# Moving the layer-0 FFN scale modulation chunks into the output-projection phase, with new temporaries for the modulation dot products

A Trainium2 kernel in Tile, reviewed for correctness before it was run.

## The reference

~~~python
import math
import jax, jax.numpy as jnp
from jax import lax
import numpy as np
D_MODEL = 1024
BATCH = 1
SEQ = 512
DEPTH = 2
GRID_W = 64
CTX_LEN = 256
HEAD_DIM = 64
MIX_WIDTH = D_MODEL
NA_WIDTH = MIX_WIDTH // 4
NA_HEADS = NA_WIDTH // HEAD_DIM
NA_WIN_ROWS = 8
NA_WIN_COLS = 16
SSD_WIDTH = MIX_WIDTH // 2
SSD_HEADDIM = 64
SSD_HEADS = SSD_WIDTH // SSD_HEADDIM
SSD_GROUPS = 2
SSD_HEADS_PER_GROUP = SSD_HEADS // SSD_GROUPS
SSD_STATE = 128
SSD_CONV = 5
SSD_CHUNK = 128
SSD_CONV_CH = SSD_WIDTH + 2 * SSD_GROUPS * SSD_STATE
GQA_WIDTH = MIX_WIDTH - NA_WIDTH - SSD_WIDTH
GQA_Q_HEADS = GQA_WIDTH // HEAD_DIM
GQA_KV_HEADS = GQA_Q_HEADS // 2
GQA_REP = GQA_Q_HEADS // GQA_KV_HEADS
Q_BLOCK = 128
ROPE_THETA = 10000.0
ROPE_PAIRS = HEAD_DIM // 4
NA_IN = 3 * NA_WIDTH
SSD_IN = SSD_WIDTH + SSD_CONV_CH + 2 * SSD_HEADS
GQA_IN = GQA_WIDTH + 2 * GQA_KV_HEADS * HEAD_DIM
IN_WIDTH = NA_IN + SSD_IN + GQA_IN
FFN_HIDDEN = -(-(8 * D_MODEL) // (3 * 256)) * 256
EPS = 1e-6
kernel_name = 'hybrid_na_ssd_gqa_dit_block'
def rms_norm(x, w):
    xf = x.astype(jnp.float32)
    y = xf * lax.rsqrt(jnp.mean(xf * xf, axis=-1, keepdims=True) + EPS)
    return y.astype(x.dtype) * w
def axial_rope(x, rows, cols):
    freqs = ROPE_THETA ** (-jnp.arange(ROPE_PAIRS, dtype=jnp.float32) / ROPE_PAIRS)
    def rotate(xh, pos):
        ang = pos[:, None] * freqs[None, :]
        ang = jnp.concatenate([ang, ang], axis=-1)[None, :, None, :]
        cos = jnp.cos(ang).astype(xh.dtype)
        sin = jnp.sin(ang).astype(xh.dtype)
        x1, x2 = jnp.split(xh, 2, axis=-1)
        return xh * cos + jnp.concatenate([-x2, x1], axis=-1) * sin
    half = HEAD_DIM // 2
    return jnp.concatenate([rotate(x[..., :half], rows), rotate(x[..., half:], cols)], axis=-1)
def gqa_softmax_attention(q, k, v):
    s = jnp.einsum('bqgrd,bkgd->bgrqk', q, k) * (HEAD_DIM ** -0.5)
    p = jax.nn.softmax(s.astype(jnp.float32), axis=-1).astype(v.dtype)
    return jnp.einsum('bgrqk,bkgd->bqgrd', p, v)
def neighbourhood_attention(u, u_c, rpb, ctx_out):
    b, l, _ = u.shape
    lc = u_c.shape[1]
    rows = l // GRID_W
    wh = min(NA_WIN_ROWS, rows)
    q, k, v = [t.reshape(b, rows, GRID_W, NA_HEADS, HEAD_DIM) for t in jnp.split(u, 3, axis=-1)]
    qc, kc, vc = [t.reshape(b, lc, NA_HEADS, HEAD_DIM) for t in jnp.split(u_c, 3, axis=-1)]
    scale = HEAD_DIM ** -0.5
    r = jnp.arange(rows)
    col = jnp.arange(GRID_W)
    r_start = jnp.clip(r - wh // 2, 0, rows - wh)
    rows_idx = r_start[:, None] + jnp.arange(wh)[None, :]
    c_start = jnp.clip(col - NA_WIN_COLS // 2, 0, GRID_W - NA_WIN_COLS)
    in_win = (col[None, :] >= c_start[:, None]) & (col[None, :] < c_start[:, None] + NA_WIN_COLS)
    dr = rows_idx - r[:, None] + NA_WIN_ROWS - 1
    dc = jnp.clip(col[None, :] - col[:, None] + NA_WIN_COLS - 1, 0, 2 * NA_WIN_COLS - 2)
    bias = rpb[:, dr[:, None, :, None], dc[None, :, None, :]].transpose(1, 0, 2, 3, 4)
    kb = k[:, rows_idx]
    vb = v[:, rows_idx]
    s_win = jnp.einsum('brqhd,brswhd->brhqsw', q, kb) * scale + bias[None]
    s_win = jnp.where(in_win[:, None, :], s_win, -jnp.inf)
    s_ctx = jnp.einsum('brqhd,bkhd->brhqk', q, kc) * scale
    n_win = wh * GRID_W
    s = jnp.concatenate([s_win.reshape(b, rows, NA_HEADS, GRID_W, n_win), s_ctx], axis=-1)
    p = jax.nn.softmax(s.astype(jnp.float32), axis=-1).astype(v.dtype)
    p_win = p[..., :n_win].reshape(b, rows, NA_HEADS, GRID_W, wh, GRID_W)
    p_ctx = p[..., n_win:]
    y = jnp.einsum('brhqsw,brswhd->brqhd', p_win, vb) + jnp.einsum('brhqk,bkhd->brqhd', p_ctx, vc)
    y = y.reshape(b, l, NA_WIDTH)
    y_c = None
    if ctx_out:
        y_c = gqa_softmax_attention(qc[:, :, :, None, :], kc, vc).reshape(b, lc, NA_WIDTH)
    return y, y_c
def depthwise_conv(x, w, bias):
    y = lax.conv_general_dilated(x, w[:, None, :], window_strides=(1,),
                                 padding=[(SSD_CONV // 2, SSD_CONV // 2)],
                                 dimension_numbers=('NWC', 'WIO', 'NWC'),
                                 feature_group_count=x.shape[-1])
    return y + bias
def ssd_scan(xs, dt, a, bm, cm, h0):
    b, l, h, p = xs.shape
    n = bm.shape[-1]
    nc = l // SSD_CHUNK
    xr = (xs * dt[..., None]).reshape(b, nc, SSD_CHUNK, h, p)
    br = bm.reshape(b, nc, SSD_CHUNK, h, n)
    cr = cm.reshape(b, nc, SSD_CHUNK, h, n)
    a_cum = jnp.cumsum((dt * a).reshape(b, nc, SSD_CHUNK, h), axis=2)
    seg = a_cum[:, :, :, None, :] - a_cum[:, :, None, :, :]
    causal = jnp.tril(jnp.ones((SSD_CHUNK, SSD_CHUNK), dtype=bool))[None, None, :, :, None]
    decay = jnp.exp(jnp.where(causal, seg, -jnp.inf))
    g = jnp.einsum('bcthn,bcshn->bctsh', cr, br) * decay
    y_diag = jnp.einsum('bctsh,bcshp->bcthp', g, xr)
    to_end = jnp.exp(a_cum[:, :, -1:, :] - a_cum)
    chunk_states = jnp.einsum('bcsh,bcshn,bcshp->bchpn', to_end, br, xr)
    chunk_decay = jnp.exp(a_cum[:, :, -1, :])
    def step(h_prev, inp):
        dec, st = inp
        return dec[:, :, None, None] * h_prev + st, h_prev
    h_final, h_enter = lax.scan(step, h0, (chunk_decay.transpose(1, 0, 2),
                                           chunk_states.transpose(1, 0, 2, 3, 4)))
    h_enter = h_enter.transpose(1, 0, 2, 3, 4)
    y_off = jnp.einsum('bcthn,bcth,bchpn->bcthp', cr, jnp.exp(a_cum), h_enter)
    return (y_diag + y_off).reshape(b, l, h, p), h_final
def ssd_mixer(u, u_c, conv_w, conv_b, dt_bias, a_log, d_skip, norm_w, ctx_out):
    f32 = jnp.float32
    a = -jnp.exp(a_log.astype(f32))
    def prep(v):
        b, l, _ = v.shape
        z, xbc, dt_raw = jnp.split(v, [SSD_WIDTH, SSD_WIDTH + SSD_CONV_CH], axis=-1)
        xbc = jax.nn.silu(depthwise_conv(xbc, conv_w, conv_b))
        xs, bm, cm = jnp.split(xbc, [SSD_WIDTH, SSD_WIDTH + SSD_GROUPS * SSD_STATE], axis=-1)
        xs = xs.reshape(b, l, SSD_HEADS, SSD_HEADDIM).astype(f32)
        bm = jnp.repeat(bm.reshape(b, l, SSD_GROUPS, SSD_STATE), SSD_HEADS_PER_GROUP, axis=2).astype(f32)
        cm = jnp.repeat(cm.reshape(b, l, SSD_GROUPS, SSD_STATE), SSD_HEADS_PER_GROUP, axis=2).astype(f32)
        dt = jax.nn.softplus(dt_raw.reshape(b, l, 2, SSD_HEADS).astype(f32) + dt_bias.astype(f32))
        return z, xs, bm, cm, dt
    def flip(t):
        return jnp.flip(t, axis=1)
    z, xs, bm, cm, dt = prep(u)
    zc, xsc, bmc, cmc, dtc = prep(u_c)
    h0 = jnp.zeros((u.shape[0], SSD_HEADS, SSD_HEADDIM, SSD_STATE), f32)
    yc_f, hc_f = ssd_scan(xsc, dtc[:, :, 0], a[0], bmc, cmc, h0)
    yc_b, hc_b = ssd_scan(flip(xsc), flip(dtc[:, :, 1]), a[1], flip(bmc), flip(cmc), h0)
    y_f, _ = ssd_scan(xs, dt[:, :, 0], a[0], bm, cm, hc_f)
    y_b, _ = ssd_scan(flip(xs), flip(dt[:, :, 1]), a[1], flip(bm), flip(cm), hc_b)
    def finish(yf, yb_flipped, xsd, zz):
        y = yf + flip(yb_flipped) + d_skip.astype(f32)[:, None] * xsd
        y = y.reshape(zz.shape).astype(zz.dtype) * jax.nn.silu(zz)
        return rms_norm(y, norm_w)
    y = finish(y_f, y_b, xs, z)
    y_c = finish(yc_f, yc_b, xsc, zc) if ctx_out else None
    return y, y_c
def gqa_attention(u, u_c, q_norm_w, k_norm_w, ctx_out):
    b, l, _ = u.shape
    lc = u_c.shape[1]
    kv_w = GQA_KV_HEADS * HEAD_DIM
    def prep(v, n):
        q, k, vv = jnp.split(v, [GQA_WIDTH, GQA_WIDTH + kv_w], axis=-1)
        q = rms_norm(q.reshape(b, n, GQA_Q_HEADS, HEAD_DIM), q_norm_w)
        k = rms_norm(k.reshape(b, n, GQA_KV_HEADS, HEAD_DIM), k_norm_w)
        return q, k, vv.reshape(b, n, GQA_KV_HEADS, HEAD_DIM)
    q, k, v = prep(u, l)
    qc, kc, vc = prep(u_c, lc)
    t = jnp.arange(l)
    rows = (t // GRID_W).astype(jnp.float32)
    cols = (t % GRID_W).astype(jnp.float32)
    q = axial_rope(q, rows, cols)
    k = axial_rope(k, rows, cols)
    k_all = jnp.concatenate([k, kc], axis=1)
    v_all = jnp.concatenate([v, vc], axis=1)
    nb = l // Q_BLOCK
    qb = q.reshape(b, nb, Q_BLOCK, GQA_KV_HEADS, GQA_REP, HEAD_DIM).transpose(1, 0, 2, 3, 4, 5)
    o = lax.map(lambda qi: gqa_softmax_attention(qi, k_all, v_all), qb)
    y = o.transpose(1, 0, 2, 3, 4, 5).reshape(b, l, GQA_WIDTH)
    y_c = None
    if ctx_out:
        qcg = qc.reshape(b, lc, GQA_KV_HEADS, GQA_REP, HEAD_DIM)
        y_c = gqa_softmax_attention(qcg, kc, vc).reshape(b, lc, GQA_WIDTH)
    return y, y_c
def swiglu(h, w_gate, w_up, w_down):
    return (jax.nn.silu(h @ w_gate) * (h @ w_up)) @ w_down
def setup_inputs(seed: int = 0) -> dict:
    key = jax.random.key(seed)
    ks = jax.random.split(key, 26)
    f32 = jnp.float32
    L = DEPTH
    def nrm(k, shape, scale):
        return jax.random.normal(k, shape, f32) * scale
    dt0 = jnp.exp(jax.random.uniform(ks[12], (L, 2, SSD_HEADS), f32, math.log(1e-3), math.log(1e-1)))
    return {
        'x': nrm(ks[0], (BATCH, SEQ, D_MODEL), 1.0),
        'c': nrm(ks[1], (BATCH, D_MODEL), 1.0),
        'ctx': nrm(ks[2], (BATCH, CTX_LEN, D_MODEL), 1.0),
        'c_ctx': nrm(ks[3], (D_MODEL,), 1.0),
        'mod_w': nrm(ks[4], (L, D_MODEL, 6 * D_MODEL), 0.5 * D_MODEL ** -0.5),
        'mod_b': nrm(ks[5], (L, 6 * D_MODEL), 0.01),
        'norm_attn_w': 1.0 + nrm(ks[6], (L, D_MODEL), 0.05),
        'norm_ffn_w': 1.0 + nrm(ks[7], (L, D_MODEL), 0.05),
        'w_in': nrm(ks[8], (L, D_MODEL, IN_WIDTH), D_MODEL ** -0.5),
        'na_rpb': nrm(ks[9], (L, NA_HEADS, 2 * NA_WIN_ROWS - 1, 2 * NA_WIN_COLS - 1), 0.1),
        'ssd_conv_w': nrm(ks[10], (L, SSD_CONV, SSD_CONV_CH), SSD_CONV ** -0.5),
        'ssd_conv_b': nrm(ks[11], (L, SSD_CONV_CH), 0.01),
        'ssd_dt_bias': dt0 + jnp.log(-jnp.expm1(-dt0)),
        'ssd_a_log': jnp.log(jax.random.uniform(ks[13], (L, 2, SSD_HEADS), f32, 1.0, 16.0)),
        'ssd_d': 1.0 + nrm(ks[14], (L, SSD_HEADS), 0.05),
        'ssd_norm_w': 1.0 + nrm(ks[15], (L, SSD_WIDTH), 0.05),
        'q_norm_w': 1.0 + nrm(ks[16], (L, HEAD_DIM), 0.05),
        'k_norm_w': 1.0 + nrm(ks[17], (L, HEAD_DIM), 0.05),
        'w_out': nrm(ks[18], (L, MIX_WIDTH, D_MODEL), MIX_WIDTH ** -0.5),
        'ffn_w_gate': nrm(ks[19], (L, D_MODEL, FFN_HIDDEN), D_MODEL ** -0.5),
        'ffn_w_up': nrm(ks[20], (L, D_MODEL, FFN_HIDDEN), D_MODEL ** -0.5),
        'ffn_w_down': nrm(ks[21], (L, FFN_HIDDEN, D_MODEL), FFN_HIDDEN ** -0.5),
        'final_norm_w': 1.0 + nrm(ks[22], (D_MODEL,), 0.05),
    }
def reference(x, c, ctx, c_ctx, mod_w, mod_b, norm_attn_w, norm_ffn_w, w_in, na_rpb,
              ssd_conv_w, ssd_conv_b, ssd_dt_bias, ssd_a_log, ssd_d, ssd_norm_w,
              q_norm_w, k_norm_w, w_out, ffn_w_gate, ffn_w_up, ffn_w_down, final_norm_w):
    cx = ctx
    splits = [NA_IN, NA_IN + SSD_IN]
    for i in range(DEPTH):
        ctx_out = i < DEPTH - 1
        mod = (jax.nn.silu(c) @ mod_w[i] + mod_b[i])[:, None, :]
        mod_c = (jax.nn.silu(c_ctx) @ mod_w[i] + mod_b[i])[None, None, :]
        sh_m, sc_m, g_m, sh_f, sc_f, g_f = jnp.split(mod, 6, axis=-1)
        csh_m, csc_m, cg_m, csh_f, csc_f, cg_f = jnp.split(mod_c, 6, axis=-1)
        h = rms_norm(x, norm_attn_w[i]) * (1.0 + sc_m) + sh_m
        hc = rms_norm(cx, norm_attn_w[i]) * (1.0 + csc_m) + csh_m
        ua, ub, ug = jnp.split(h @ w_in[i], splits, axis=-1)
        uca, ucb, ucg = jnp.split(hc @ w_in[i], splits, axis=-1)
        ya, yca = neighbourhood_attention(ua, uca, na_rpb[i], ctx_out)
        yb, ycb = ssd_mixer(ub, ucb, ssd_conv_w[i], ssd_conv_b[i], ssd_dt_bias[i], ssd_a_log[i],
                            ssd_d[i], ssd_norm_w[i], ctx_out)
        yg, ycg = gqa_attention(ug, ucg, q_norm_w[i], k_norm_w[i], ctx_out)
        x = x + g_m * (jnp.concatenate([ya, yb, yg], axis=-1) @ w_out[i])
        hf = rms_norm(x, norm_ffn_w[i]) * (1.0 + sc_f) + sh_f
        x = x + g_f * swiglu(hf, ffn_w_gate[i], ffn_w_up[i], ffn_w_down[i])
        if ctx_out:
            cx = cx + cg_m * (jnp.concatenate([yca, ycb, ycg], axis=-1) @ w_out[i])
            hcf = rms_norm(cx, norm_ffn_w[i]) * (1.0 + csc_f) + csh_f
            cx = cx + cg_f * swiglu(hcf, ffn_w_gate[i], ffn_w_up[i], ffn_w_down[i])
    return rms_norm(x, final_norm_w)
_drawn_inputs = setup_inputs
def setup_inputs(seed=0):
    import zlib
    import numpy as np
    out = dict(_drawn_inputs(seed))
    spreads = {}
    factors = {'mod_b': 3.386,
     'na_rpb': 35.344,
     'ssd_conv_b': 8.0,
     'ssd_d': 5.556,
     'ssd_norm_w': 3.674,
     'q_norm_w': 8.0,
     'k_norm_w': 8.0,
     'norm_ffn_w': 2.699}
    for name, (base, spread) in spreads.items():
        noise = np.random.default_rng([zlib.crc32(name.encode()), seed]).standard_normal(out[name].shape)
        drawn = base * np.exp(spread * noise) if base else spread * noise
        out[name] = __import__('jax').numpy.asarray(drawn.astype(out[name].dtype))
    for name, factor in factors.items():
        out[name] = (out[name] * factor).astype(out[name].dtype)
    return out
~~~

## The kernel before

This version passed the check below.

Parts that the change does not touch are left out, as marked.

~~~python
import math
from contextlib import ExitStack
import concourse.bass as bass
import concourse.tile as tile
from concourse import mybir
from concourse._compat import with_exitstack
F32 = mybir.dt.float32
F32R = mybir.dt.float32r
AF = mybir.ActivationFunctionType
ALU = mybir.AluOpType
AX = mybir.AxisListType
P = 128
D = 1024
KB = 8
NX = 512
NC = 256
NT = NX + NC
NHID = 22
EPS = 1e-6
L = 2
WK = [1, 0, 6, 7, 2, 3, 4, 5]
UCFG = [(0, 42, 0.5, 44, 22, 46, 47, 48), (0, 28, 0.5, 30, 0, 31, 32, 33)]
@with_exitstack
def hybrid_kernel(ctx: ExitStack, tc: tile.TileContext, a, out, dbg=None):
    nc = tc.nc
    dbg = dbg or {}
    cst = ctx.enter_context(tc.tile_pool(name="cst", bufs=1))
    sb = ctx.enter_context(tc.tile_pool(name="sb", bufs=1))
    ps = ctx.enter_context(tc.tile_pool(name="ps", bufs=1, space=bass.MemoryType.PSUM))
    dr = ctx.enter_context(tc.tile_pool(name="dr", bufs=1, space=bass.MemoryType.DRAM))
# ... lines 31 to 34 left out
    def T(pool, tag, bufs, shape, dt=F32):
        return pool.tile(shape, dt, tag=tag, bufs=bufs, name=nm(tag))
    XT = ["KA", "KA", "KB", "KB", "QN", "QN", "QN", "QN"]
    HT = ["HY"] * 4 + ["HS"] * 4 + ["HZ"] * 4 + ["PHA"] * 2 + ["PHB"] * 2
    GT = ["GV"] * 2 + ["GX"] * 4 + ["GB"] * 2 + ["GT"] * 2 + ["GC"] * 2 + ["GK", "GR", "GR", "GR"]
    BUFS = {t: (XT + HT + GT).count(t) for t in XT + HT + GT}
    BUFS.update(XFB=2, YO=1, HD=1)
    def slot(tag, dt=F32, shape=(P, NT)):
        return T(sb, tag, BUFS[tag], list(shape), dt)
    def ma(shape=(P, 776), dt=F32):
        return T(sb, "MA", 2, list(shape), dt)
    def mb(shape=(P, 776), dt=F32):
        return T(sb, "MB", 2, list(shape), dt)
    def mc(shape, dt=F32):
# ... lines 49 to 51 left out
    def sb_(shape=(P, 256), dt=F32):
        return T(sb, "SB", 2, list(shape), dt)
    def tiny(n):
        if n <= 16:
            return T(sb, "tiny", 14, [P, n])
        return T(sb, "tiny36", 5, [P, n]) if n <= 36 else T(sb, "tiny96", 4, [P, n])
    def ps_s():
        return T(ps, "S", 2, [P, 1024])
    def ps_t():
        return T(ps, "PT", 2, [P, 512])
    def ps_sm():
        return T(ps, "sm", 2, [P, 512])
    class Split:
        def __init__(self):
            self.t = [ps_t(), None]
        def __getitem__(self, idx):
            c0, c1 = idx[1].start, idx[1].stop
# ... lines 69 to 80 left out
    WB = {"wr": 2, "wh": 3, "wl": 3, "vh": 2, "vl": 2}
    V = nc.vector
    S = nc.scalar
    G = nc.gpsimd
    PE = nc.tensor
    POW = G
    c0 = cst.tile([P, 146], F32, name="c0", tag="c0")
# ... lines 88 to 91 left out
    ones = cst.tile([P, P], F32, name="ones", tag="ones")
    V.memset(ones, 1.0)
    mhalf = cst.tile([P, 64], F32, name="mhalf", tag="mhalf")
    V.memset(mhalf, -0.5)
    def load_consts():
        ncol = a["cpk1"].shape[1]
        c1 = cst.tile([P, ncol], F32, name="c1", tag="c1")
        nc.scalar.dma_start(c1, a["cpk1"])
        nrow = a["crow"].shape[1]
        c2 = cst.tile([P, nrow], F32, name="c2", tag="c2")
# ... lines 102 to 117 left out
        for l in range(L):
            V.tensor_scalar_mul(r["convw"][l], r["convw"][l], 0.5)
            V.tensor_scalar_mul(r["convb"][l], r["convb"][l], 0.5)
            V.tensor_scalar_mul(r["qnw"][l], r["qnw"][l], 0.125)
            S.activation(r["alog"][l], r["alog"][l], AF.Exp)
            V.tensor_scalar_mul(r["alog"][l], r["alog"][l], -1.0)
        return r
    cs = cst.tile([P, KB, 32], F32, name="cs", tag="cs")
    V.memset(cs, 0.0)
    sg0 = tiny(16)
    S.activation(sg0, cv, AF.Silu)
    V.tensor_copy(cs[:, :, 0:2], sg0.rearrange("p (k v) -> p k v", v=2))
    modT = [[None] * 12 for _ in range(L)]
    def mod_loads(l, c, tags):
        w, k = [], 0
        for tag in tags:
            if tag in ("wh", "wl"):
                wt, n = T(sb, tag, WB[tag], [P, 2, 512]), 2
            else:
                wt, n = T(sb, tag, BUFS[tag], [P, 1, 512]), 1
            src = a["mod_w"][k * P : (k + n) * P, c * 512 : (c + 1) * 512]
            nc.sync.dma_start(wt, src.rearrange("(k p) n -> p k n", p=P))
            w += [wt[:, i, :] for i in range(n)]
            k += n
        return w
    def mod_chunk(l, c, w):
        pm = ps_s()
        for k in range(KB):
            j = k % 4
            PE.matmul(
                pm[32 * j : 32 * j + 32, 0:512], lhsT=cs[:, k, :], rhs=w[k],
                start=(k < 4), stop=(k >= 4), tile_position=(0, 32 * j),
            )
        pt = pm[:, 0:8]
        ms = [sa() for _ in range(2)]
        for hf in range(2):
            V.tensor_copy(ms[hf], pm[:, hf * 256 : hf * 256 + 256])
        for i in range(4):
            o = (i % 2) * P
            PE.matmul(pt[:, 2 * i : 2 * i + 2], lhsT=ms[i // 2][:, o : o + P], rhs=sel, start=True, stop=True)
        m = cst.tile([P, 4, 2], F32, name=f"mod{l}_{c}", tag=f"mod{l}_{c}")
        V.tensor_tensor(
            m, pt.rearrange("p (s v) -> p s v", v=2),
            mod_b[l][:, 4 * c : 4 * c + 4].unsqueeze(2).to_broadcast([P, 4, 2]), ALU.add,
        )
        modT[l][c] = m
    def mod_rows():
        r = []
        for i, tag in enumerate(("XFB", "XFB", "YO", "HD")):
            t = T(sb, tag, BUFS[tag], [P, 512])
            x = (ma, mb)[i % 2]([P, 512])
            nc.sync.dma_start(x, a["cvec"][:, i * 512 : i * 512 + 512].to_broadcast([P, 512]))
            S.activation(t, x, AF.Tanh, scale=0.5)
            V.scalar_tensor_tensor(t, t, 1.0, x, ALU.add, ALU.mult)
            S.activation(t, t, AF.Copy, scale=0.5)
            r.append(t)
        return r
    def mod_dots(l, c, rows, ptile, aside):
        acc = tiny(16)
        for b in range(4):
            src = a["mod_wT"][l, 4 * c + b]
            if not aside:
                w = T(sb, "wr", 2, [P, 1024])
                nc.sync.dma_start(w, src)
            for hf in range(2):
                hs_ = slice(hf * 512, hf * 512 + 512)
                if aside:
                    wv = slot("QN")[:, 0:512]
                    nc.sync.dma_start(wv, src[:, hs_])
                else:
                    wv = w[:, hs_]
                for v in range(2):
                    o = 8 * hf + 2 * b + v
                    x, p_ = rows[2 * v + hf], ptile() if v == 0 else wv
                    if aside:
                        G.tensor_tensor(out=p_, in0=wv, in1=x, op=ALU.mult)
                        S.activation(p_, p_, AF.Copy, accum_out=acc[:, o : o + 1])
                    else:
                        V.tensor_tensor_reduce(
                            out=p_, in0=wv, in1=x, scale=1.0, scalar=0.0, op0=ALU.mult, op1=ALU.add,
                            accum_out=acc[:, o : o + 1],
                        )
            if b < 3:
                yield
        V.tensor_tensor(acc[:, 0:8], acc[:, 0:8], acc[:, 8:16], ALU.add)
        m = cst.tile([P, 4, 2], F32, name=f"mod{l}_{c}", tag=f"mod{l}_{c}")
        V.tensor_tensor(
            m, acc[:, 0:8].rearrange("p (s v) -> p s v", v=2),
            mod_b[l][:, 4 * c : 4 * c + 4].unsqueeze(2).to_broadcast([P, 4, 2]), ALU.add,
        )
        modT[l][c] = m
        yield
    def mod_ap(l, which, d, v):
        return modT[l][which * 2 + d // 4][:, d % 4, v : v + 1]
    def scale_tiles(l, which, nw):
        res = []
        for i in range(2):
            c = which * 2 + i
            t = cst.tile([P, 4, 2], F32, name=f"sc{l}_{c}", tag=f"sc{l}_{c}")
            V.scalar_tensor_tensor(
                t, modT[l][c], 1.0, nw[:, 4 * i : 4 * i + 4].unsqueeze(2).to_broadcast([P, 4, 2]),
                ALU.add, ALU.mult,
            )
            res.append(t)
        return res
    def rsqrt_small(ssq, n, inv):
        v = tiny(n)
        V.tensor_scalar(out=v, in0=ssq, scalar1=inv, scalar2=EPS, op0=ALU.mult, op1=ALU.add)
        return rsqrt(v, n)
    def rsqrt(v, n):
        y = tiny(n)
        POW.tensor_tensor(out=y, in0=v, in1=mhalf[:, 0:n], op=ALU.pow)
        t = tiny(n)
        V.scalar_tensor_tensor(t, y, -0.5, y, ALU.mult, ALU.mult)
        V.tensor_tensor(t, t, v, ALU.mult)
        r = tiny(n)
        V.scalar_tensor_tensor(r, t, 1.5, y, ALU.add, ALU.mult)
        return r
# ... lines 236 to 256 left out
    def make_h(l, xT, h, pbs, part, shi, sc):
        v, c0, c1 = part
        n = c1 - c0
        for d in range(KB):
            aside = d in (2, 4, 6)
            t1 = (mb if aside else ma)([P, NX])[:, 0:n]
            hi, lo = h[0][d][:, c0:c1], h[1][d][:, c0:c1]
            s_ = sc[d // 4][:, d % 4, v : v + 1]
# ... lines 265 to 279 left out
    def proj_ws(pt, wh, wl, xh, xl, nk, segs, ks=None):
        order = ks or list(range(nk))
        for k in order:
            w0 = wh[:, k * P : (k + 1) * P]
            w1 = wl[:, k * P : (k + 1) * P]
            for i, (w, xx) in enumerate(((w0, xh[k]), (w0, xl[k]), (w1, xh[k]))):
                for c0, c1 in segs:
                    ins = PE.matmul(
                        pt[:, c0:c1], lhsT=w, rhs=xx[:, c0:c1],
                        start=(k == (0 if len(order) == 1 else order[0]) and i == 0),
                        stop=(k == (nk - 1 if len(order) == 1 else order[-1]) and i == 2),
                    )
        return ins.ins
    def proj_as(pt, ws, n, kper, xh, xl, t):
        for k in range(KB):
# ... lines 295 to 297 left out
            for i, (s, w) in enumerate(((h0, wh), (h0, wl), (l0, wh))):
                PE.matmul(
                    pt[:, 0:n], lhsT=s, rhs=w[:, o : o + n],
                    start=(k == 0 and i == 0), stop=(k == KB - 1 and i == 2),
                )
    def load_half(dst, src, r0, half, n):
        nc.sync.dma_start(dst[64 * half : 64 * half + 64, 0:n].bitcast(F32), src[r0 : r0 + 64, 0:n])
    def prep_q(src, r0, n):
        Q = slot("QN", F32R)
# ... lines 307 to 309 left out
    def prep_k(src, r0):
        r = []
        for i in range(2):
            K = slot("KA" if i == 0 else "KB", F32R)
# ... lines 314 to 317 left out
    def attn(V2, xk, kts, qcols, bias, yout):
# ... lines 319 to 323 left out
        def scores(qk, j, qi):
# ... lines 325 to 327 left out
            for i, K in enumerate((K1, K2)):
# ... lines 329 to 332 left out
                PE.matmul(st[:, 512:768], lhsT=Q[:, q0 : q0 + P], rhs=K[:, 512:768], start=(i == 0), stop=(i == 1))
            m = ms[j, qi] = tiny(8)
            if bias is not None:
                if j not in t2:
                    t2[j] = bias(j)
                V.tensor_tensor_reduce(
# ... lines 339 to 354 left out
        def transposes(j, qi):
            t_ = ph[j, qi] = slot("PH" + "AB"[j], F32, (P, 6, P))
            for i in range(ng):
                n = min(3, nkt - 3 * i)
                pt = ps_t()
                for k in range(n):
                    kk = 3 * i + k
# ... lines 362 to 377 left out
        return [
            (lambda qk, j=j, qi=qi: scores(qk, j, qi), lambda j=j, qi=qi: normalise(j, qi),
             lambda j=j, qi=qi: transposes(j, qi), (lambda qi=qi: values(qi)) if j else None, j,
             (lambda j=j: t2.update({j: bias(j)})) if bias is not None and qi == 0 else None)
            for j in range(2) for qi in range(2)
        ]
    xT = [slot(t) for t in XT]
    ssq0 = tiny(12)
    def load_tok(tb):
        src = a["x"][tb * P : (tb + 1) * P, :] if tb < 4 else a["ctx"][(tb - 4) * P : (tb - 3) * P, :]
        for hf in range(2):
            pt = (ps_t if hf == 0 else ps_sm)()
            xin = (ma if hf == 0 else mb)([P, 512])
            nc.sync.dma_start(xin, src[:, hf * 512 : hf * 512 + 512])
            for i in range(4):
# ... lines 393 to 403 left out
    C = load_consts()
# ... lines 405 to 416 left out
    mw = [mod_loads(0, 1, ["wh", "wl", "XFB", "XFB", "YO", "HD"]), mod_loads(0, 3, HT[4:8] + HT[12:16])]
    ssq1 = tiny(6)
    rstd = []
    for c0, c1 in ((0, 4), (4, 6)):
# ... lines 421 to 424 left out
    for l in range(L):
        last = l == L - 1
        ntok = NX if last else NT
        xsegs = [(0, NX)]
        asegs = [(0, NX), (NX, NT)]
        osegs = xsegs if last else asegs
        ntt = ntok // P
        xcp = [(0, 0, NX), (1, NX, NT)]
        tparts = [(0, 0, 256), (0, 256, NX)] if last else xcp
        sc1 = scale_tiles(l, 1, naw[l])
        hh, hl = h_tiles()
        for r_, part in zip(rstd, xcp):
            make_h(l, xT, (hh, hl), r_, part, 0, sc1)
        xsp = []
        def wblk(i):
            return load_w(a["w_blk"][l, i].rearrange("p k c -> p (k c)"), 1024)
        def spill(pt, n, name, scale, perm):
            if perm:
                hi, lo = ma([P, NT], F32R), mb([P, NT], F32R)
            else:
                hi, lo = (T(sb, "pr", 3, [P, NT], F32R) for _ in range(2))
            for c0, c1 in [(0, 512)] + ([(512, n)] if n > 512 else []):
                sv, hv, lv = pt[:, c0:c1], hi[:, c0:c1], lo[:, c0:c1]
                if perm and c0 == 0:
                    sv = sv.rearrange("p (r c) -> p c r", c=64)
                    hv, lv = (z.rearrange("p (c r) -> p c r", r=8) for z in (hv, lv))
                if scale == 1.0:
                    split(hv, lv, sv)
                else:
                    split(hv, lv, sv, scale)
            r = []
            for t in (hi, lo):
                d = dr.tile([P, NT], F32, name=nm(name), tag=nm(name))
                nc.scalar.dma_start(d[:, 0:n], t[:, 0:n].bitcast(F32))
                r.append(d)
            return r
        ws = [wblk(i) for i in range(2)]
        pts = [ps_s(), Split()]
        for seg in osegs:
            for k in range(KB):
                for w, pt in zip(ws, pts):
                    proj_ws(pt, w[0], w[1], hh, hl, KB, [seg], [k])
        for d in range(KB):
            t = dr.tile([P, NT], F32, name=nm("xsp"), tag=f"xsp{l}_{d}")
            nc.sync.dma_start(t[:, 0:ntok], xT[d][:, 0:ntok])
            xsp.append(t)
        nqk = [spill(pts[i], ntok, "nq", 0.125, True) for i in range(2)]
        md = iter(())
        if not last:
            rows = mod_rows()
            md = (
                0
                for c in range(4, 10)
                for _ in mod_dots(
                    0, c, rows, lambda: slot("KA")[:, 0:512], True
                )
            )
        step_md = lambda n: [next(md, None) for _ in range(n)]
        for i in range(2, 4):
            step_md(4)
            w = wblk(i)
            pt = ps_s()
            proj_ws(pt, w[0], w[1], hh, hl, KB, asegs)
            nqk.append(spill(pt, NT, "nk", 1.0, True))
        wv = [wblk(4 + b) for b in range(2)]
        wkv = []
        for i in range(3):
            k0, k1 = 3 * i, min(3 * i + 3, 8)
            src = a["w_kvdt"][l, :, k0:k1, :].rearrange("p k c -> p (k c)")
            wkv.append(load_w(src, (k1 - k0) * 272, "w" if i == 2 else "v"))
        Vn = []
        for b in range(2):
            step_md(4)
            w = wv[b]
            pt = ps_s()
            proj_ws(pt, w[0], w[1], hh, hl, KB, asegs)
            t = mb([P, NT])
            S.activation(
                t[:, 0:512].rearrange("p (c r) -> p c r", r=8), pt[:, 0:512].rearrange("p (r c) -> p c r", c=64),
                AF.Copy,
            )
            S.activation(t[:, 512:768], pt[:, 512:768], AF.Copy)
            vt = slot("GV", F32, (P, 6, P))
            for i in range(2):
                pt = ps_t()
                for k in range(3):
                    PE.transpose(pt[:, k * P : (k + 1) * P], t[:, (3 * i + k) * P : (3 * i + k + 1) * P], ident)
                V.tensor_copy(vt[:, 3 * i : 3 * i + 3, :], pt[:, 0:384].rearrange("p (t c) -> p t c", c=P))
            Vn.append(vt)
        ydr = [dr.tile([P, NT], F32, name=nm("ydr"), tag=nm("ydr")) for _ in range(4)]
        nhalf = 2 if last else 3
        def na_bias(h, half):
            t2 = slot("GR", F32, (P, 2, 48, 8))
            rp = a["rpb"][l, h]
            for i in range(2):
                r0 = 32 - 16 * (half + i)
                nc.sync.dma_start(t2[:, i], rp[:, r0 : r0 + 48, :])
            G.tensor_tensor(
                out=t2, in0=t2, in1=nam[:, half : half + 2].unsqueeze(3).to_broadcast([P, 2, 48, 8]), op=ALU.add
            )
            return [t2[:, i].rearrange("p c r -> p (c r)") for i in range(2)]
        def na_sets():
            for b in range(2):
# ... lines 528 to 559 left out
        raws = [slot("GR", F32, (P, 6, P)) for _ in range(3)]
        ssr = tiny(36)
        if last:
            V.memset(ssr, 1.0)
        gqk = [None] * 3
# ... lines 565 to 604 left out
        def head_tr(i, n):
            pt = Split()
            for t in range(n // P):
                PE.transpose(pt[:, t * P : (t + 1) * P], raws[i][:, t, :], ident)
            gqk[i] = spill(pt, n, "gq", 1.0, False)
        def p_kv():
            for t in range(6):
                pt = ps_sm() if t % 2 else ps_t()
                proj_as(pt, wkv, 272, 3, hh, hl, t)
                V.tensor_copy(Vg[:, t, :], pt[:, 128:256])
                V.tensor_tensor(dtr[:, t, :], pt[:, 256:272], dtb[l], ALU.add)
                head_in(pt[:, 0:P], 0, t)
                step_md(1)
        def p_q():
            wq = [load_w(a["w_q"][l, i].rearrange("p k c -> p (k c)"), 1024) for i in range(2)]
            for t in range(ntt):
                pt = ps_sm() if t % 2 else ps_t()
                proj_as(pt, wq, 256, 4, hh, hl, t)
                for i in range(2):
                    head_in(pt[:, i * P : (i + 1) * P], 1 + i, t)
                step_md(1)
        def gqa_sets():
            for g in range(2):
# ... lines 628 to 633 left out
                for half in range(nhalf):
                    def yout(pv, qi, g=g, half=half):
                        k = 6 + g
                        if yh[k] is None:
                            yh[k], yl[k] = (mb([P, NT], F32R) if g else slot("GV", F32R) for _ in range(2))
                        o = 256 * half + P * qi
                        split(yh[k][:, o : o + P], yl[k][:, o : o + P], pv[:, 0:P])
# ... lines 641 to 647 left out
        def p_xbc(b):
            conly = last and b >= 6
            w = wblk(6 + b)
            pt = Gap(ps_s())
            proj_ws(pt, w[0], w[1], hh, hl, KB, xsegs if conly else asegs)
            pt = pt.t
            wid = 512 if conly else 772
            if not conly:
                V.memset(pt[:, 512:516], 0.0)
            ac = mb()
            S.activation(
                ac[:, 0:wid], pt[:, 0:wid], AF.Identity, scale=convw[l][:, b, 2:3], bias=convb[l][:, b : b + 1]
# ... lines 660 to 669 left out
            V.scalar_tensor_tensor(o[:, 0:512], th[:, 0:512], 1.0, ac[:, 0:512], ALU.add, ALU.mult)
            if not conly:
                V.scalar_tensor_tensor(o[:, 512:768], th[:, 516:772], 1.0, ac[:, 516:772], ALU.add, ALU.mult)
            if b >= 4:
                (BT, CT)[b // 6][b % 2] = o
            xb[b] = o
        def p_xtr(b):
            o = xb[b]
            if b < 6:
                if b >= 4:
                    Bs[b - 4] = slot("GB", F32, (P, 6, P))
                for i in range(2):
                    pt = ps_t()
                    for k in range(3):
                        t = 3 * i + k
# ... lines 685 to 691 left out
        zsp = [dr.tile([P, 6, 256], F32, name=nm("zsp"), tag=nm("zsp")) for _ in range(2)]
        def p_z(g):
            wz = [load_w(a["w_z"][l, g, i].rearrange("p k c -> p (k c)"), 1024, "w" if last and g else "v") for i in range(2)]
            for t in range(ntt):
                yield
                pt = ps_sm() if t % 2 else ps_t()
                proj_as(pt, wz, 256, 4, hh, hl, t)
                th = T(sb, "zt", 2, [P, 256])
# ... lines 700 to 703 left out
        def decays():
            dtv = T(sb, "dtv", 1, [P, 6, 16])
            dA = T(sb, "dA", 1, [P, 6, 16])
            fl = lambda t: t.rearrange("p c h -> p (c h)")
            tmp = tiny(96)
            e1 = tiny(96)
            s1 = tiny(96)
            s2 = tiny(96)
            V.tensor_scalar_mul(tmp, fl(dtr), -1.0)
            V.tensor_tensor(tmp, fl(dtr), tmp, ALU.min)
# ... lines 714 to 728 left out
            EX = T(sb, "EX", 1, [P, 5, 6, 16])
            S.activation(EX.rearrange("p a c h -> p (a c h)"), pd[:, 0:480], AF.Exp)
            ncum = T(sb, "dtr", 1, [P, 6, 16])
            crow = []
            pc = ps_t()
            for i, m in enumerate((mU, mL)):
                PE.matmul(pc[0:96, i * P : (i + 1) * P], lhsT=fl(dA), rhs=m, start=True, stop=True)
            cT = sa()
            S.activation(cT[0:96, :], pc[0:96, 0:256], AF.Copy)
            for i in range(2):
# ... lines 739 to 742 left out
                t = dr.tile([1, 96 * P], F32, name=nm("crow"), tag=nm("crow"))
# ... lines 744 to 754 left out
        for b in range(8):
            p_xbc(b)
            step_md(3)
            if not last:
                for _ in range((1, 2, 2, 1, 1, 2, 2, 0)[b]):
                    next(zs[b // 4])
# ... lines 761 to 779 left out
        def diag(c, g):
# ... lines 781 to 801 left out
            V.tensor_tensor(gl, pg, mL, ALU.mult)
            xfb = ma([P, 2, 4, 64])
            for i in range(2):
                G.tensor_tensor(
# ... lines 806 to 812 left out
            for h in range(4):
                o = py[:, h * 64 : h * 64 + 64]
                PE.matmul(o, lhsT=E[:, h, :], rhs=xfb[:, 0, h, :], start=True, stop=False)
                PE.matmul(o, lhsT=Wb[:, h, :], rhs=xfb[:, 1, h, :], start=False, stop=True)
            ydst = ysl(g, c)
            V.tensor_tensor(ydst, py, ydst, ALU.add)
# ... lines 819 to 826 left out
        def steps():
# ... lines 828 to 840 left out
            for i, dd in seq:
# ... lines 842 to 845 left out
                if i < 5:
                    if i > 0:
# ... lines 848 to 850 left out
                        )
                    pst = ps_t()
                    for g in range(2):
                        PE.matmul(
# ... lines 855 to 862 left out
                yield
                if i > 0 and c in ych:
                    py = ps_t()
                    for g in range(2):
                        PE.matmul(
# ... lines 868 to 886 left out
        YT = ["GX"] * 4 + ["GB"] * 2 + ["GT"] * 2
        def gate(c0, c1):
            nz = (ntt + 2) // 3
            ssy = tiny(4)
            for i, c in enumerate((c0, c1)):
                for g in range(2):
# ... lines 893 to 895 left out
                    S.activation(sq, yy, AF.Square, accum_out=ssy[:, 2 * g + i : 2 * g + i + 1])
            ss2 = tiny(2)
            V.tensor_tensor(ss2, ssy[:, 0:2], ssy[:, 2:4], ALU.add)
            ry = rsqrt_small(ss2, 2, 1.0 / 512)
# ... lines 900 to 902 left out
        def y_out(b):
            k = 2 + b
            yh[k], yl[k] = (slot(t, F32R) for t in YT[2 * b : 2 * b + 2])
            for t0 in range(0, ntt, 3):
                n = min(3, ntt - t0)
                pt = ps_t()
                for t in range(n):
                    PE.transpose(
# ... lines 911 to 914 left out
        def y_in(b):
            src = ma([P, NT])
            nc.sync.dma_start(src[:, 0:ntok], ydr[b][:, 0:ntok])
            yh[b] = slot("GR", F32R)
# ... lines 919 to 925 left out
        def scores(i):
            if i >= nu:
                return
            si, prep, u = units[i]
            if si not in preps:
                preps[si] = prep()
                if si == 3:
# ... lines 933 to 936 left out
            u[0](lambda: preps[si][u[4]])
            if i + 2 < nu and units[i + 2][2][5]:
                units[i + 2][2][5]()
        def spread_over(n, u0, u1):
            return [u0 + (u1 - u0) * i / n for i in range(n)]
        for _ in md:
            pass
        xT = []
        dA = [0, 2, 4, 5, 1, 3, 6, 7]
        dch = ([4, 5] if not last else []) + [0, 3, 1, 2]
        dgs = [diag(c, g) for c in dch for g in range(2)]
        nd = len(dgs)
        st_ = steps()
        def tick(t):
            if t % 3 == 1 and t // 3 + 1 < nd:
                next(dgs[t // 3 + 1])
            for k in range(t // 3, t // 3 - 2, -1):
                if 0 <= k < nd and 0 < t - 3 * k < 6:
                    next(dgs[k], None)
        U = UCFG[l]
        ev = [(u, 0, lambda t=t: tick(t)) for t, u in enumerate(spread_over(3 * nd + 3, U[0], U[1]))]
        ev += [(u, 1, lambda: next(st_, None)) for u in spread_over(36, U[2], U[3])]
        if not last:
            ev.append((U[4], 2, lambda: gate(4, 5)))
        ev.append((6, 2, load_z))
# ... lines 962 to 967 left out
        def events(u):
            while ev and ev[0][0] <= u:
                ev.pop(0)[2]()
        next(dgs[0])
        if last:
            next(zs[1])
        else:
            scores(0)
        for n, _ in enumerate(z for g in zs for z in g):
            if last and n == 5:
                scores(0)
            if n == (6 if last else 0):
                scores(1)
                units[0][2][1]()
# ... lines 982 to 995 left out
        pend()
        acc = None
        def residual(d, pt, which, prts, sqacc):
            nonlocal acc
            for v, c0, c1 in prts:
                V.scalar_tensor_tensor(
                    xT[d][:, c0:c1], pt[:, c0:c1], mod_ap(l, which, d, v), xT[d][:, c0:c1], ALU.mult, ALU.add
                )
            if not sqacc:
                return None
            c0, c1 = prts[0][1], prts[-1][2]
            if d == 0:
                acc = mc([P, NT])
                sq = acc[:, c0:c1]
            else:
                sq = mb([P, NT])[:, c0:c1]
            S.activation(sq, xT[d][:, c0:c1], AF.Square)
            if 0 < d < KB - 1:
                V.tensor_tensor(acc[:, c0:c1], acc[:, c0:c1], sq, ALU.add)
            return sq
        def token_sums(src, n):
            pq = ps_sm()
            for tb in range(n):
                ins = PE.matmul(
                    pq[:, tb : tb + 1], lhsT=src[:, tb * P : (tb + 1) * P], rhs=ones[:, 0:1], start=True, stop=True
                )
            return pq[:, 0:n], ins.ins
        fin = False
        def tail_blocks(load, nk, xh, xl, which, order, then):
            d0, d1 = KB - 2, KB - 1
            ws = [load(d) for d in (d0, d1)]
            pts = [ps_s() for _ in ws]
            rs = []
            ins = None
            def block(i, part):
                c = [part[1:]]
                last_ = proj_ws(pts[i], ws[i][0], ws[i][1], xh, xl, nk, c, order)
                return last_, residual(d0 + i, pts[i], which, [part], True)
            def sums(part, sq):
                _, c0, c1 = part
                n = (c1 - c0) // P
                qa, _ = token_sums(acc[:, c0:c1], n)
                qs, ins = token_sums(sq, n)
                va, v = tiny(n), tiny(n)
                V.tensor_scalar(out=va, in0=qa, scalar1=1.0 / D, scalar2=EPS, op0=ALU.mult, op1=ALU.add)
                V.scalar_tensor_tensor(v, qs, 1.0 / D, va, ALU.mult, ALU.add)
                return rsqrt(v, n), ins
            def row(part, r_):
                rs.append(r_ if fin and last else spread(r_, part[2] - part[1]))
            block(0, tparts[0])
            _, sq = block(1, tparts[0])
            for p0, p1 in zip(tparts, tparts[1:]):
                block(0, p1)
                r_, ins = sums(p0, sq)
                with tc.issue_after(ins):
                    ins, sq = block(1, p1)
                with tc.issue_after(ins):
                    row(p0, r_)
            r_, _ = sums(tparts[-1], sq)
            row(tparts[-1], r_)
            for part, r_ in zip(tparts, rs):
                then(part, r_)
        def load_wo(d, i=1):
            return load_w(a["w_out"][l, d, :, 4 * i : 4 * i + 4].rearrange("p k c -> p (k c)"), 512)
        for i, d in enumerate(dA):
            events(nu + i)
            w = load_wo(d, 0)
            pt = ps_s()
            proj_ws(pt, w[0], w[1], [yh[k] for k in WK[0:4]], [yl[k] for k in WK[0:4]], 4, osegs)
            residual(d, pt, 2, parts(ntok), False)
            events(nu + i + 0.5)
        events(1e9)
        ysh, ysl_ = [yh[k] for k in WK[4:8]], [yl[k] for k in WK[4:8]]
        for d in range(KB - 2):
            w = load_wo(d)
            pt = ps_s()
            proj_ws(pt, w[0], w[1], ysh, ysl_, 4, osegs)
            residual(d, pt, 2, parts(ntok), True)
        sc2 = scale_tiles(l, 4, nfw[l])
        hs2 = []
        def norm2(part, r_):
            if not hs2:
                hs2.extend(h_tiles())
            make_h(l, xT, hs2, r_, part, 3, sc2)
        tail_blocks(load_wo, 4, ysh, ysl_, 2, None, norm2)
        hh, hl = hs2
        def load_gu(name, j):
            return load_w(a[name][l, j].rearrange("p k c -> p (k c)"), 1024)
        def final(part, r_):
            if part[1] == 0:
                for i in range(2):
                    fw.append(slot(HT[i])[:, 0:512])
                    nc.scalar.dma_start(fw[i], a["fnw"][:, i * 512 : i * 512 + 512].to_broadcast([P, 512]))
            for t in range(part[1] // P, part[2] // P):
                tt = t - part[1] // P
                for i in range(2):
                    pt = ps_t()
                    for d in range(4):
                        PE.transpose(pt[:, d * P : (d + 1) * P], xT[4 * i + d][:, t * P : (t + 1) * P], ident)
                    o = (ma if i == 0 else mb)([P, 512])
                    V.scalar_tensor_tensor(o, pt, r_[:, tt : tt + 1], fw[i], ALU.mult, ALU.mult)
                    nc.sync.dma_start(out[t * P : (t + 1) * P, i * 512 : i * 512 + 512], o)
        fw = []
        md = iter(())
        if not last:
            rows = mod_rows()
            md = (
                0
                for z in [(0, 10), (0, 11)] + [(1, c) for c in range(12)]
                for _ in mod_dots(*z, rows, ps_t, False)
            )
        j0 = 0
        groups = [8, 7, 7]
        for gi, ng in enumerate(groups):
            gh, gl_ = [], []
            for j in range(j0, j0 + ng):
                if j == 0:
                    ws = [load_gu(n, 0) for n in ("w_gate", "w_up")]
                    pg, pu = ps_s(), Split()
                    for part in tparts:
                        for k in range(KB):
                            for w, pt in zip(ws, (pg, pu)):
                                proj_ws(pt, w[0], w[1], hh, hl, KB, [part[1:]], [k])
                else:
                    w = load_gu("w_gate", j)
                    pg = ps_s()
                    proj_ws(pg, w[0], w[1], hh, hl, KB, osegs)
                step_md(int(j > 1))
                sg = ma([P, NT])
                S.activation(sg[:, 0:ntok], pg[:, 0:ntok], AF.Silu)
                if j > 0:
                    w = load_gu("w_up", j)
                    pu = ps_s()
                    proj_ws(pu, w[0], w[1], hh, hl, KB, osegs)
                gg = mb([P, NT])
                for c0, c1 in osegs if j == 0 else [(0, ntok)]:
                    V.tensor_tensor(gg[:, c0:c1], pu[:, c0:c1], sg[:, c0:c1], ALU.mult)
                hi = slot(GT[2 * (j - j0)], F32R)
                lo = slot(GT[2 * (j - j0) + 1], F32R)
                split(hi[:, 0:ntok], lo[:, 0:ntok], gg[:, 0:ntok])
                gh.append(hi)
                gl_.append(lo)
                step_md(j % 2 if j > 1 else 0)
            fin = gi == len(groups) - 1
            def load_dn(d):
                return load_w(a["w_down"][l, d, :, j0 : j0 + ng, :].rearrange("p k c -> p (k c)"), ng * P)
            for d in range(KB - 2 if fin else KB):
                w = load_dn(d)
                pt = ps_s()
                proj_ws(pt, w[0], w[1], gh, gl_, ng, osegs)
                residual(d, pt, 5, parts(ntok), fin)
                step_md(1)
            for _ in md if fin else ():
                pass
            if fin:
                rstd = []
                tail_blocks(load_dn, ng, gh, gl_, 5, None, final if last else lambda p_, r_: rstd.append(r_))
            j0 += ng
def _layout(inp):
# ... lines 1155 to 1213 left out
    r["cpk1"] = c(np.concatenate(per, 1))
    rows = [g["ssd_dt_bias"].reshape(2, 16), g["ssd_a_log"].reshape(2, 16), g["ssd_d"], g["q_norm_w"], g["k_norm_w"]]
    r["crow"] = c(np.concatenate([v.reshape(-1) for v in rows])[None])
    return r
def kernel(**inputs):
    import concourse.bacc as _bacc
    from concourse.bass_utils import run_bass_kernel_spmd as _run
    arrs = _layout(inputs)
    nc = _bacc.Bacc("TRN2", target_bir_lowering=False, num_devices=1, dynamic_dma_scratch_size=1024)
    arrays, aps = {}, {}
    for k, v in arrs.items():
        arrays[f"in_{k}_dram"] = v
        aps[k] = nc.dram_tensor(f"in_{k}_dram", v.shape, mybir.dt.from_np(v.dtype), kind="ExternalInput").ap()
    o = nc.dram_tensor("out_0_dram", (512, 1024), F32, kind="ExternalOutput").ap()
# ... lines 1228 to 1232 left out
~~~

## The change

The layer-0 modulation chunks 8 and 9 are needed only by the FFN norm. They leave the GpSimd/ScalarE side path that runs beside the projections and become VectorE dot products spread between the output-projection blocks. The broadcast silu rows are rebuilt once at the start of that phase and kept for the remaining FFN-phase chunks. The row temporaries now all come from the `MA` tag, and the dot-product accumulator gets its own one-slot tag, so that neither competes with tiles that the new phase holds.

~~~diff
--- before.py
+++ after.py
@@ -164,17 +164,17 @@
     def mod_rows():
         r = []
         for i, tag in enumerate(("XFB", "XFB", "YO", "HD")):
             t = T(sb, tag, BUFS[tag], [P, 512])
-            x = (ma, mb)[i % 2]([P, 512])
+            x = ma([P, 512])
             nc.sync.dma_start(x, a["cvec"][:, i * 512 : i * 512 + 512].to_broadcast([P, 512]))
             S.activation(t, x, AF.Tanh, scale=0.5)
             V.scalar_tensor_tensor(t, t, 1.0, x, ALU.add, ALU.mult)
             S.activation(t, t, AF.Copy, scale=0.5)
             r.append(t)
         return r
     def mod_dots(l, c, rows, ptile, aside):
-        acc = tiny(16)
+        acc = T(sb, "macc", 1, [P, 16])
         for b in range(4):
             src = a["mod_wT"][l, 4 * c + b]
             if not aside:
                 w = T(sb, "wr", 2, [P, 1024])
@@ -473,9 +473,9 @@
         if not last:
             rows = mod_rows()
             md = (
                 0
-                for c in range(4, 10)
+                for c in range(4, 8)
                 for _ in mod_dots(
                     0, c, rows, lambda: slot("KA")[:, 0:512], True
                 )
             )
@@ -1058,20 +1058,27 @@
         def load_wo(d, i=1):
             return load_w(a["w_out"][l, d, :, 4 * i : 4 * i + 4].rearrange("p k c -> p (k c)"), 512)
         for i, d in enumerate(dA):
             events(nu + i)
+            if not last and i == 0:
+                rows = mod_rows()
+                md = (0 for c in (8, 9) for _ in mod_dots(0, c, rows, ps_t, False))
             w = load_wo(d, 0)
             pt = ps_s()
             proj_ws(pt, w[0], w[1], [yh[k] for k in WK[0:4]], [yl[k] for k in WK[0:4]], 4, osegs)
             residual(d, pt, 2, parts(ntok), False)
+            step_md(int(i > 1))
             events(nu + i + 0.5)
         events(1e9)
         ysh, ysl_ = [yh[k] for k in WK[4:8]], [yl[k] for k in WK[4:8]]
         for d in range(KB - 2):
             w = load_wo(d)
             pt = ps_s()
             proj_ws(pt, w[0], w[1], ysh, ysl_, 4, osegs)
             residual(d, pt, 2, parts(ntok), True)
+            step_md(1)
+        for _ in md:
+            pass
         sc2 = scale_tiles(l, 4, nfw[l])
         hs2 = []
         def norm2(part, r_):
             if not hs2:
@@ -1097,9 +1104,8 @@
                     nc.sync.dma_start(out[t * P : (t + 1) * P, i * 512 : i * 512 + 512], o)
         fw = []
         md = iter(())
         if not last:
-            rows = mod_rows()
             md = (
                 0
                 for z in [(0, 10), (0, 11)] + [(1, c) for c in range(12)]
                 for _ in mod_dots(*z, rows, ps_t, False)
~~~

## The check

The check is the build for the chip, then a run in the instruction-level simulator with its race detector on. The run must end, and the outputs must be finite and agree with the reference within bounds. The ways it can end:

A. it passes
B. a data race: two accesses to the same memory (SBUF, PSUM or DRAM) that nothing orders, a PSUM bank conflict among them
C. a semaphore race: a wait that different increments can meet, or an increment or clear that is not ordered with a wait and can change what the wait sees
D. deadlock or hang: instructions wait on each other for ever, whether the build finds the cycle, the simulator stops, or the run times out
E. NaN or inf turns up in an output or on the way
F. wrong values: finite, but they differ from the reference by more than the check allows
G. a read of memory that was never written or still holds another tile's data, or an access out of bounds
H. the build refuses the kernel: no space, an operand or instruction that the hardware rules do not allow, or a check of the builder such as low-precision accumulation
I. the chip stops the program with an error

## The review, before the run

**Which chunks are needed, and when.** `scale_tiles(l, 4, ...)` reads `modT[0][8]` and `modT[0][9]`. `mod_ap(l, 2, ...)` needs chunks 4 and 5, and `make_h(..., 3, sc2)` needs 6 and 7. The side path still makes 4 to 7 and is drained by `for _ in md: pass` before `xT = []`.

Each `mod_dots` yields four times, and `modT` is set before the fourth yield, so chunks 8 and 9 take eight steps. The first loop gives six (`int(i > 1)`, i = 2..7) and the second gives six more. The new drain before `sc2` closes any remainder. The FFN generator still starts at chunk 10. Its nine steps over j = 2..7 cover the eight that `residual(..., 5, ...)` needs, as before.

**Python scoping.** `step_md` reads `md` through the closure, so rebinding works. Both generators read the same `rows`. In layer 1 `md` is `iter(())`, so the new steps and drain do nothing. `acc` in `mod_dots` is local and separate from the residual's `acc`.

**`macc`, one slot.** Only one `mod_dots` is open at a time, and each generator is drained before the next begins. The next chunk's first write waits only for the previous final add into `m`, which is earlier in the code. Columns `8*hf + 2*b + v` cover 0..15, so nothing unwritten is read.

**`MB` to `MA`.** GQA group 1 holds both `MB` slots (`mb([P, NT], F32R) if g`). They are `yh[7]` and `yl[7]`, and `WK[0:4]` reads them in all eight blocks of the first loop. An `mb` row temporary there would wait for block 7. The `wr` tiles of the intervening steps would then block `load_wo` if `load_w` stages through `wr`, closing a cycle. Taking all four from `ma` avoids this. Each is consumed by the tanh and multiply that follow. The visible `ma` users nearby, `y_in`'s `src` and `xfb`, are transient.

**`XFB`, `YO`, `HD` deserve the least trust.** `rows` now holds all four slots from the first output block through the FFN. Any new tile of those tags inside that span would wait for FFN dot products that themselves come later.

The likely users are the SSD steps. In layer 0 nu = 2·3·4 + 2·3·4 = 48. `UCFG` ends ticks by 42 and steps by 44, and the last three entries are 46, 47 and 48. `events(nu + i)` at i = 0 pops everything up to 48 before `mod_rows()`.

The visible parts of `y_out` use `GX`/`GB`/`GT` and PT. `tail_blocks` now runs with `rows` live, and the body of `spread` is not shown. The startup loads chunk 1 through `XFB`, `YO` and `HD` while `rstd` is being built, which suggests that `spread` uses other tags.

**PSUM and `wr`.** `ps_t` tiles are written by VectorE and die within the step. VectorE writes leave the accumulate bits alone (the Trainium skill, PSUM page), and the visible matmul groups begin with `start=True`. Each `wr` tile is loaded and finished between two yields, the same pattern the FFN phase already ran beside `load_gu`. Tile orders the in-place product into `wv` after the v = 0 read.

**Space.** `macc` adds 64 bytes per partition, and the `tiny` count is not lowered. A rough sum of visible tags (forty 3072-byte slots, weights, temporaries, constants) comes close to the 224 KiB limit, so a build refusal is possible but cannot be shown from the visible code.

**Numerics.** Chunks 8 and 9 switch from a GpSimd product with a ScalarE sum to a VectorE fp32 reduce. Chunks 10 and 11 already use that path and passed.

Chances: A 74%, B 2%, C 1%, D 11%, E 1%, F 2%, G 2%, H 6%, I 1%.
Forecast: A

## The result

The version passed the check.

## An earlier try

An earlier version of this change deadlocked:

~~~text
DeadlockException: Deadlock detected!
Tile MB_1009_4839 (needed by I-4840, InstDMACopy from kernel.py::169) is waiting for a slot of tag 'MB' of pool 'sb' (bufs=2); all of that tag's slots are held by MB_934_4550, MB_935_4551.
Tile wr_1049_5047 (needed by I-5048, InstDMACopy from kernel.py::275) is waiting for a slot of tag 'wr' of pool 'sb' (bufs=2); all of that tag's slots are held by wr_1035_4984, wr_1046_5039.
If the tiles on a line above must be live at the same time, raise bufs= for their tag or give some of them another tag.
  line 1234, in kernel: with tile.TileContext(nc, schedule_with_timeline_sim=True) as tc:
~~~

From that version to this one:

~~~diff
--- before.py
+++ after.py
@@ -159,27 +159,27 @@
         V.tensor_tensor(
             m, pt.rearrange("p (s v) -> p s v", v=2),
             mod_b[l][:, 4 * c : 4 * c + 4].unsqueeze(2).to_broadcast([P, 4, 2]), ALU.add,
         )
         modT[l][c] = m
     def mod_rows():
         r = []
         for i, tag in enumerate(("XFB", "XFB", "YO", "HD")):
             t = T(sb, tag, BUFS[tag], [P, 512])
-            x = (ma, mb)[i % 2]([P, 512])
+            x = ma([P, 512])
             nc.sync.dma_start(x, a["cvec"][:, i * 512 : i * 512 + 512].to_broadcast([P, 512]))
             S.activation(t, x, AF.Tanh, scale=0.5)
             V.scalar_tensor_tensor(t, t, 1.0, x, ALU.add, ALU.mult)
             S.activation(t, t, AF.Copy, scale=0.5)
             r.append(t)
         return r
     def mod_dots(l, c, rows, ptile, aside):
-        acc = tiny(16)
+        acc = T(sb, "macc", 1, [P, 16])
         for b in range(4):
             src = a["mod_wT"][l, 4 * c + b]
             if not aside:
                 w = T(sb, "wr", 2, [P, 1024])
                 nc.sync.dma_start(w, src)
             for hf in range(2):
                 hs_ = slice(hf * 512, hf * 512 + 512)
                 if aside:
                     wv = slot("QN")[:, 0:512]
~~~

## Which parts matter

Each of these was run through the same check:

- the change without its part at lines 168 to 168 (from `x = (ma, mb)[i % 2]([P, 512])`) of the kernel before: deadlocked ("DeadlockException: Deadlock detected! / Tile MB_1009_4839 (needed by I-4840, InstDMACopy from kernel.py::169) is waiting for a slot of tag 'MB' of pool 'sb' (bufs=2); all of that tag's slots are held by MB_934_4550, MB_935_4551. / Tile wr_1049_5047 (needed by I-5048, InstDMACopy from kernel.py::275) is waiting for a slot of tag 'wr' of pool 'sb' (bufs=2); all of that tag's slots are held by wr_1035_4984, wr_1046_5039.")
- the change without its part at lines 176 to 176 (from `acc = tiny(16)`) of the kernel before: passed the check
- the change without its part at lines 477 to 477 (from `for c in range(4, 10)`) of the kernel before: passed the check

## Why

**What the change does to the slots.** The second `mod_rows()` call of layer 0 now runs at `if not last and i == 0`, before the first output block. The dot products for chunks 8 and 9 are stepped between blocks by `step_md(int(i > 1))` and `step_md(1)`. Each step takes a tile from `wr`, which has two slots.

**The row temporaries decide the outcome.** `x = ma([P, 512])` replaces `x = (ma, mb)[i % 2]([P, 512])`. The run with only that line restored deadlocked, with the same message as the earlier try.

Code order makes the cycle visible.

- First come the holders, `MB_934_4550` and `MB_935_4551`. They fit `yh[7]` and `yl[7]`, which `yout` takes with `mb([P, NT], F32R) if g`. The message itself does not name them.
- Next comes the waiter `MB_1009_4839`, the `x` of `mod_rows` at block 0. It is needed by the DMA at line 169.
- After the waiter come the holders' last readers. `WK[0:4]` is `[1, 0, 6, 7]`, so every one of the eight blocks reads index 7. The slots come free only after block i = 7.

So an earlier tile waits for readers that stand later in the code. That alone would only delay the rows. The `wr` tag closes the cycle.

- The steps after blocks 2 and 3 each fill one `wr` tile, then read `rows`. Each dot product with `hf` = 1 needs `rows[1]` or `rows[3]`, the two that used `mb`.
- Both `wr` slots then wait for rows that wait for block 7.
- The message shows `wr_1049_5047` wanted by a DMA at line 275, among the left-out lines 265 to 279. This fits the weight staging of `load_w` for the next block.
- The names fit too, if the hidden `nm` numbers every tile in turn. A step takes two `ptile()` tiles after its `wr` tile, so 1046 is followed by 1047 and 1048, then 1049.

Without that weight no later block runs, and block 7 is never reached. With all four temporaries on `MA`, each is read by the tanh and by `V.scalar_tensor_tensor(t, t, 1.0, x, ...)` and then dies, so the rows do not wait for block 7.

**The accumulator.** `macc` holds one slot, and only one `mod_dots` is open at a time. With `acc = tiny(16)` restored the kernel passed, so this part is not what avoids the deadlock.

**The side path.** With `range(4, 10)` restored the kernel also passed. Chunks 8 and 9 are then traced twice and `modT` is bound to the later tile. The shorter range removes repeated work and is not needed for a right result.

**Order of production and use.** One chunk takes four steps, so chunks 8 and 9 take eight. The first loop gives six and the second gives six more. `modT[0][8]` and `modT[0][9]` are therefore bound before `scale_tiles(l, 4, nfw[l])`. `for _ in md: pass` covers any remainder and here finds none. With too few steps and no such drain, `scale_tiles` would meet `None` while tracing (not run). Chunks 4 to 7 are still drained before `xT = []`.

**Rows held longer.** `XFB`, `YO` and `HD` stay occupied from block 0 through the FFN dot products. A new tile of those tags in between, with readers needed before the FFN, could close another cycle (not run). The pass shows that no such deadlock exists.

**In-place product.** For `v` = 1 the output is `wv` itself. The `v` = 0 dot reads `wv` earlier in the code, and Tile tracks that overwrite.

**Not settled.** The bodies of `load_w` and `spread` and parts of the SSD steps are left out. The new steps, the moved `mod_rows()` and the drain were not run separately.

## On a chip

Slots are settled at build, so the absence of a slot deadlock does not depend on the simulator's timing. Whether the chip's fused multiply-and-sum into `accum_out` agrees with the simulator within the bounds is not shown; the code already used that form for layer-0 chunks 10 and 11 and for layer 1, but no chip run is printed. Whether the move saves time on a chip is likewise not shown.

## The review in hindsight

The forecast was right, and the deciding step was the paragraph on `MB` to `MA`. It placed `yh[7]` and `yl[7]` in both `MB` slots, saw from `WK[0:4]` that all eight blocks read them, and said that "an `mb` row temporary there would wait for block 7". It then added that `wr` tiles of the steps would block `load_wo`, "closing a cycle". The run with that line restored deadlocked on exactly these two tags.

Its condition "if `load_w` stages through `wr`" was fair, since that body is left out. The tool message supports it with a `wr` tile wanted by a DMA at line 275.

The review gave "least trust" to `XFB`, `YO` and `HD`. That was fair, since their other users may stand in hidden lines, and they held. Of the three parts taken out in turn, the one that deadlocked was the row temporary, which the review had already closed.

## What to carry to other kernels

When work moves to a new place, list which tags are fully held there and which later instruction releases each slot. A short-lived temporary that was harmless at its old place can deadlock when its tag is held until the end of a loop it now feeds. Follow the wait through every shared staging tag: in the earlier try two stalled steps were enough to fill `wr` and stop the blocks that would have freed `MB`.
